# A change to a kernel

A Trainium2 kernel in raw Bass. Each change is traced through the code before it is run; then its result is given, and at the end why.

## The inputs

From the reference program:

~~~python
D_MODEL = 1024
BATCH = 1
SEQ = 256
DEPTH = 2
HEAD_DIM = 64
SWA_Q_HEADS = 8
SWA_KV_HEADS = 2
SWA_WINDOW = 128
MOBA_HEADS = 8
MOBA_BLOCK = 256
MOBA_TOPK = 3
MOBA_Q_CHUNK = 32
D_FF = 4 * D_MODEL
ROPE_THETA = 10000.0
NORM_EPS = 1e-6
NEG_INF = -1e30
SWA_Q_W = SWA_Q_HEADS * HEAD_DIM
SWA_KV_W = SWA_KV_HEADS * HEAD_DIM
MOBA_W = MOBA_HEADS * HEAD_DIM
IN_SPLITS = [SWA_Q_W, SWA_KV_W, SWA_KV_W, MOBA_W, MOBA_W, MOBA_W, D_MODEL, D_MODEL]
IN_W = int(sum(IN_SPLITS))
IN_OFFSETS = [int(o) for o in np.cumsum(IN_SPLITS)[:-1]]
_gather_bh = jax.vmap(jax.vmap(_take_blocks))
GRID_W = 64
CTX_LEN = 256
EPS = 1e-6
N_MIXERS = 3
POOL_SLOT, ATTN_SLOT, SGU_SLOT = 0, 1, 2
N_POOL_LAYERS = len(range(POOL_SLOT, DEPTH, N_MIXERS))
N_ATTN_LAYERS = len(range(ATTN_SLOT, DEPTH, N_MIXERS))
N_SGU_LAYERS = len(range(SGU_SLOT, DEPTH, N_MIXERS))
CTX_LAST_READER = max([i for i in range(DEPTH) if i % N_MIXERS == ATTN_SLOT], default=-1)
POOL_WINDOWS = (2, 4, 8, 16)
def setup_inputs(seed=0):
    out = dict(first_inputs(seed))
    for name, value in second_inputs(seed + 1).items():
        if name != "x":
            out[name + "_2"] = value
    return out
def setup_inputs(seed=0):
    import zlib
    import numpy as np
    out = dict(_drawn_inputs(seed))
    spreads = {}
    factors = {'rms_mix': 7.011,
     'q_norm_swa': 8.0,
     'k_norm_swa': 8.0,
     'q_norm_moba': 8.0,
     'k_norm_moba': 8.0,
     'swa_sinks': 8.0,
     'ctx_2': 3.568,
     'norm1_g_2': 8.0,
     'norm2_g_2': 5.165,
     'pool_b_2': 7.707,
     'pool_ls_2': 8.0,
     'attn_qg_2': 8.0,
     'attn_kg_2': 8.0,
     'moe_brg_2': 21.959,
     'moe_bre_2': 8.0}
    for name, (base, spread) in spreads.items():
        noise = np.random.default_rng([zlib.crc32(name.encode()), seed]).standard_normal(out[name].shape)
        drawn = base * np.exp(spread * noise) if base else spread * noise
        out[name] = __import__('jax').numpy.asarray(drawn.astype(out[name].dtype))
    for name, factor in factors.items():
        out[name] = (out[name] * factor).astype(out[name].dtype)
    return out
~~~

## The kernel

This version passes the check below. Parts that the changes do not touch are left out, as marked.

~~~python
from contextlib import ExitStack
from itertools import islice
import numpy as np
import concourse.bass as bass
from concourse import mybir
F32 = mybir.dt.float32
F32R = mybir.dt.float32r
I32 = mybir.dt.int32
ALU = mybir.AluOpType
ACT = mybir.ActivationFunctionType
AX = mybir.AxisListType
P = 128
D = 1024
DT = D // P
S = 256
S2 = 512
# ... lines 17 to 24 left out
SCALE = HD ** -0.5
# ... lines 26 to 29 left out
LAYER = 57
POOL_UNIT = 2 * LAYER
N_GROUP = 4
IN_GROUP = N_EXP // N_GROUP
# ... lines 34 to 36 left out
MOE0 = POOL_UNIT + 1
QKV = MOE0 + SLOTS[0] + 1
ATT = QKV + 6
WO = ATT + 16
MOE1 = WO + 4
# ... lines 42 to 112 left out
class Signal:
    def __init__(self, sem, step=1):
        self.sem, self.step, self.value, self.values = sem, step, 0, {}
    def on(self, *name):
        self.value += self.step
        assert self.values.get(name, self.value) == self.value, name
        self.values[name] = self.value
        return self.sem, self.step
    def at(self, *name):
        return self.sem, self.values.get(name, 0)
# ... lines 123 to 131 left out
    def wait_ge(self, sem, value):
        assert value > 0
        if self.seen.get(id(sem), 0) < value:
            self.seen[id(sem)] = value
            self.engine.wait_ge(sem, value)
# ... lines 137 to 174 left out
def weight_units(a):
    units = {}
    for l in range(2):
        g = LAYER * l
# ... lines 179 to 184 left out
        for i, (what, q, j) in enumerate(mlp_order()):
            units[g + 25 + i] = [(0, DT, unit_of(a["w_up"][l], 0, q * D + j * UC) if what == "up" else
                                  unit_of(a["w_down"][l], q * DT, j * UC))]
    units[POOL_UNIT] = [(0, DT, unit_of(a["pool_w_2"][0].rearrange("g c d -> (g c) d"), 0, 0))]
    for i, j in enumerate((4, 5, 0, 1, 2, 3)):
        units[QKV + i] = [(0, DT, unit_of(a["attn_wqkv_2"][0], 0, j * UC))]
    for j in range(4):
        units[WO + j] = [(0, DT, unit_of(a["attn_wo_2"][0], 0, j * UC))]
# ... lines 193 to 200 left out
def loading_order():
# ... lines 202 to 205 left out
    order, sent, due, step = [(-1, item) for item in (*alone[:7], ("w", 0), alone[7])], 8, 8.0, -1
    behind = iter(products)
    pace = [0.6] * 9 + [0.0] * 8 + [0.5] * 4 + [1.15] * 4 + [1.0] * 4 + [0.86] * 28
    for u in range(POOL_UNIT + 1):
        due = min(due + pace[u], 48) if u < LAYER else due + (0.5 if u < LAYER + 9 else 0.62 if u > LAYER + 23 else 0)
        want = min(len(alone), int(due + 1e-6))
        order += [(step, item) for item in alone[sent:want]]
        sent = max(sent, want)
        order += [(u - 3, item) for item in islice(behind, PRODUCT_STEPS.count(u - 3))]
        step = max(step, u - 2)
        if u:
            order.append((step, ("w", u)))
        if u >= 2:
            step = u - 1
    assert sent == len(alone)
    for slot in range(SLOTS[0]):
        order += [(MOE0, ("g", 0, slot)), (MOE0, ("u", 0, slot))]
    last = iter(mods[early:])
    for step, u, pairs in ((QKV - 1, QKV, 0), (QKV - 1, QKV + 1, 0), (QKV, QKV + 2, 2), (QKV + 1, QKV + 3, 2),
# ... lines 225 to 232 stand in the diff
def conditions(layer, chunk):
    if layer < 2:
        return [(0, layer)]
    return [(1, layer)] + ([(2, layer + 2)] if layer == 2 or chunk < 2 else [])
class ModTable:
    def __init__(self, order):
        steps = range(-1, MOE1 + 1)
        self.feeds, self.rows, self.cols, self.products = ({step: [] for step in steps} for _ in range(4))
        self.acc, self.before, self.last, self.previous = {}, {}, {}, {}
        self.batches, self.batch_of = [], {}
        holder, taken, close, waiting = [None] * ACCS, 0, {}, []
        for p, (step, item) in enumerate(order):
            if item[0] in ("w", "mod"):
                self.feeds[step].append((p, item))
# ... lines 247 to 249 left out
            if leading(item):
                if (chunk, pair) == (0, 3):
                    self.rows[step].append(len(self.batches))
                    self.cols[step].append(len(self.batches))
                    self.batches.append([(0, 1), (0, 0)])
                continue
            if two_fold(item):
                self.products[step].append((p, item))
                if pair == 3:
                    assert not waiting and step % LAYER not in (*range(8, 17), 24, 55, 56)
                    batch = [(row, chunk) for _, row in conditions(layer, chunk)]
                    self.rows[step].append(len(self.batches))
                    self.cols[step + 1].append(len(self.batches))
# ... lines 263 to 267 left out
            for n, (_, row) in enumerate(conditions(layer, chunk)):
                key = row, chunk
                if pair == 0:
                    before = holder[taken % ACCS]
                    self.acc[key], self.before[key] = taken % ACCS, before
                    assert before is None or close.get(before, MOE1) <= step, (key, before, step)
                    holder[taken % ACCS] = key
                    taken += 1
                if pair < 3:
                    continue
                self.last[key] = p, n
                waiting.append(key)
                if len(waiting) < 2 and key not in ((0, 2), (0, 5)):
                    continue
                done = WO - 1 if step >= MOE0 else min(step + (3 if step % LAYER < 9 else 2), POOL_UNIT)
                done = done if step >= 0 else -1
                while done not in (-1, POOL_UNIT) and (
                        self.rows[done] or done < POOL_UNIT and 8 <= done % LAYER <= 16):
                    done += 1
                batch = len(self.batches)
                self.rows[done].append(batch)
                self.cols[done if self.at_once(done) else done + 1].append(batch)
                for old in waiting:
                    close[old], self.batch_of[old] = done, batch
                self.batches.append(waiting)
                waiting = []
        assert not waiting
    @staticmethod
    def at_once(step):
        return step in (-1, POOL_UNIT) or step < POOL_UNIT and step % LAYER == 24
def build(nc, a, out):
    with ExitStack() as ctx:
        at = [-(-nc.sbuf_base // 64) * 64]
        def sb(name, shape, dt=F32, offset=None):
            size = 4 * int(np.prod(shape[1:]))
            if offset is None:
                offset = at[0]
                at[0] += -(-size // 64) * 64
                assert at[0] <= nc.sbuf_usable_end, (name, at[0], nc.sbuf_usable_end)
            return nc.alloc_sbuf_tensor_at(name, shape, dt, offset=offset), offset
        raw, _ = sb("raw", [P, RAW_SLOTS, UNIT])
        w_hi, w_hi_at = sb("w_hi", [P, SPLIT_SLOTS, DT, UC], F32R)
        w_lo, w_lo_at = sb("w_lo", [P, SPLIT_SLOTS, DT, UC], F32R)
        x, _ = sb("x", [P, DT, S2])
        h_hi2, big1 = sb("h_hi2", [P, DT, S2], F32R)
        h_lo2, _ = sb("h_lo2", [P, DT, S2], F32R)
        h_hi1, _ = sb("h_hi1", [P, DT, S], F32R, offset=big1)
        h_lo1, _ = sb("h_lo1", [P, DT, S], F32R, offset=big1 + 8192)
        att_room, _ = sb("att_room", [P, 8, D], F32, offset=big1)
        gate_tanh, _ = sb("gate_tanh", [P, 16, S], F32, offset=big1 + 16384)
        u_hi2, big2 = sb("u_hi2", [P, DT, S2], F32R)
        u_lo2, _ = sb("u_lo2", [P, DT, S2], F32R)
# ... lines 320 to 325 left out
        k_att, _ = sb("k_att", [P, 4, S2], F32, offset=big2 + 24576)
# ... lines 327 to 341 left out
        h_all = [sb("h_all0", [P, DT, S2], F32, offset=big2)[0], sb("h_all1", [P, DT, S], F32, offset=big2)[0]]
# ... lines 343 to 375 left out
        stats, _ = sb("stats", [P, 16, 12])
# ... lines 377 to 381 left out
        h_dram = [nc.dram_tensor(f"h_rows{i}", [S2 // (i + 1), D], F32).ap() for i in range(2)]
        y_dram = [nc.dram_tensor(f"y_rows{i}", [(TILES[i] - 1) * P + 1, D], F32).ap() for i in range(2)]
        psum = ctx.enter_context(nc.psum_tensor("psum", [P, 8, 512], F32))
        def signal(name, step=1):
            return Signal(ctx.enter_context(nc.semaphore(name)), step)
# ... lines 387 to 400 left out
        multiplied, turned, summed, scored, weighed = (signal(n) for n in (
            "multiplied", "turned", "summed", "scored", "weighed"))
        w_rounded, copied, rounded, root, expd = (signal(n) for n in (
            "w_rounded", "copied", "rounded", "root", "expd"))
        w_rest, mod_v, mod_col, added, rest, shaped, stat, routed = (signal(n) for n in (
            "w_rest", "mod_v", "mod_col", "added", "rest", "shaped", "stat", "routed"))
        pooled = signal("pooled")
        signals = [*in_raw, *in_rows, *in_tokens, in_ident, in_cst, in_pos, in_small, in_masks, in_window, in_rope,
                   *stored, *in_h_row, *in_down, *in_raw_over, *in_down_over, h_kept, *y_kept, no_row, *in_y_tok, multiplied,
                   turned, summed, scored, weighed, w_rounded, copied, rounded, root, expd, w_rest, mod_v, mod_col, added, rest, shaped, stat, routed,
                   pooled]
# ... lines 412 to 427 left out
        order = loading_order()
        table = ModTable(order)
        ring_of = {item: p % RAW_SLOTS for p, (_, item) in enumerate(order)}
        place_of = {item: p for p, (_, item) in enumerate(order)}
# ... lines 432 to 466 left out
        paired = {table.batches.index([(row, item[2]) for _, row in conditions(item[1], item[2])]): p
                  for p, (_, item) in enumerate(order) if two_fold(item) and item[3] == 3}
        last_lead = order.index((-1, ("mod", 0, 0, 3)))
# ... lines 470 to 481 left out
        def head2(h):
            r = slice(HD * (h % 2), HD * (h % 2) + HD)
            kv = h // 4
            return (q_att[r, h // 2, :], k_att[r, kv, :], head_rows(0, h),
                    lambda kt: vv[:, kt, kv * HD:(kv + 1) * HD])
# ... lines 487 to 507 left out
        def split_slot(g):
            return g % SPLIT_SLOTS if g <= POOL_UNIT else (g - QKV if g < ATT else g - WO + 6) % SPLIT_SLOTS
        def split_before(g):
            if g <= POOL_UNIT:
# ... lines 512 to 514 left out
            return (g - SPLIT_SLOTS,) if g < ATT else ((QKV + 3, QKV + 4, QKV + 5, WO)[g - WO],)
        def low_of(kind, layer, s, half):
            return pooled.at("low", kind, layer, half) if s == 0 else w_rest.at(kind, layer, s, 1)
# ... lines 518 to 529 left out
        def emptied(p):
            gone = order[p - RAW_SLOTS][1]
# ... lines 532 to 537 left out
            if gone[2] == 0:
                return [(w_rounded, gone), (pooled, ("low", *gone[:2], 1))]
# ... lines 540 to 545 left out
        def sync_program(e):
            for v, name in enumerate(("c", "c_2", "c_ctx_2")):
# ... lines 548 to 550 left out
            for p, (_, item) in enumerate(order):
# ... lines 552 to 559 left out
                if kind in ("w", "mod") or item[2] < N_EXP:
# ... lines 561 to 563 left out
                    if kind == "w":
                        dst = raw[:, slot, :].rearrange("p (k c) -> p k c", c=UC)
                        for part, (k0, k, src) in enumerate(units[item[1]]):
                            last = part == len(units[item[1]]) - 1
                            e.dma_start(dst[:, k0:k0 + k, :], src).then_inc(
                                *in_raw[slot].on(p, "all" if last else part))
# ... lines 570 to 591 left out
        def tensor_program(e):
            freed = {}
            def claim(b):
                for sig, name in freed.pop(b, ()):
                    e.wait_ge(*sig.at(*name))
            def mm(o, lhs, rhs, start, stop):
                return e.matmul(o, lhs, rhs, start=start, stop=stop, skip_group_check=True)
# ... lines 599 to 602 left out
            def sum_rows(n):
                claim(7)
                e.wait_ge(*in_cst.at("cst"))
                for row, chunk in table.batches[n]:
                    e.wait_ge(*mod_v.at(*table.last[row, chunk], 1))
                for i, key in enumerate(table.batches[n]):
# ... lines 609 to 650 left out
            def close(g):
# ... lines 652 to 654 left out
                for n in table.rows[g]:
# ... lines 656 to 658 left out
                    if g == POOL_UNIT:
# ... lines 660 to 662 left out
            def close_norm(g):
                for n in table.rows[g]:
                    sum_cols(n)
            def product(g, b, n, hi, lo, hi_ready, lo_ready):
# ... lines 667 to 685 left out
                if not 9 <= g % LAYER < 17:
# ... lines 687 to 692 left out
            def sum_pair(stage, t, first, n):
                e.wait_ge(*pooled.at("sq", stage, t))
# ... lines 695 to 785 left out
            def key_scale(l, j):
                b = AUX["ms", j]
                claim(b)
                e.wait_ge(*stat.at("rstd", l, j))
# ... lines 790 to 794 left out
                d.then_inc(*turned.on("scale", l, j))
# ... lines 796 to 803 left out
            def keys_twice(l):
                e.wait_ge(*pooled.at("qk", l, 0))
                for i, dup in enumerate((C_DUP0, C_DUP1)):
# ... lines 807 to 822 left out
            def attention1(l):
                g0 = LAYER * l + 9
                hi_ready, lo_ready = h_ready(("a", l))
                after(l, 9)
                for k in range(10):
                    if k < 8:
                        for h in (2 * k, 2 * k + 1):
                            claim(2 + h % 2)
                            qj, kj = head1(h)[3:5]
                            e.wait_ge(*pooled.at("qk", l, qj))
                            if kj[0] == "kd":
                                e.wait_ge(*copied.at("kd", l, kj[1]))
                            else:
                                e.wait_ge(*pooled.at("qk", l, kj[1]))
                        for qt, n in ((0, P), (1, S)):
                            for h in (2 * k, 2 * k + 1):
                                q, keys = head1(h)[:2]
                                d = mm(psum[:, 2 + h % 2, SPANS[qt]], q[:, qt * P:(qt + 1) * P], keys[:, 0:n], True, True)
                                if qt:
                                    d.then_inc(*scored.on(l, h))
                                    freed[2 + h % 2] = [(stat, ("mask", l, h))]
                        product(g0 + k, GATE_BANKS[k % 2], S, h_hi1, h_lo1, hi_ready, lo_ready)
                        freed[GATE_BANKS[k % 2]] = [(copied, ("gate", l, k))]
                    if 1 <= k <= 8:
                        for h in (2 * k - 2, 2 * k - 1):
                            b = 4 + h % 2
                            claim(b)
                            e.wait_ge(*stat.at("p", l, h))
                            for j, (qt, kt) in enumerate(BLOCKS):
                                first = SPANS[qt].start + kt * P
# ... lines 853 to 875 left out
            def layer(l):
                g0 = LAYER * l
# ... lines 878 to 916 left out
                close_norm(g0 + 24)
# ... lines 918 to 921 left out
                n = S if l == 0 else S2
                for i, (what, g, j) in enumerate(mlp):
# ... lines 924 to 942 left out
            stage, g = ("p", 0), POOL_UNIT
# ... lines 944 to 972 left out
            for t in range(DT):
# ... lines 974 to 988 left out
                if t % 2 and t > 1:
                    sum_pair(stage, t - 3, t == 3, S2)
            idle(4, 2)
            sum_pair(stage, 6, False, S2)
            norm(stage)
            def moe(layer):
# ... lines 995 to 1093 left out
                def downs(s):
                    at_, first, last = s % 2, s % IN_GROUP == 0, s % IN_GROUP == IN_GROUP - 1
# ... lines 1096 to 1115 left out
                    for c in range(2):
                        d = mm(psum[:, 5 + c, :], ut_hi[:, at_, 0, :], dn_low0[:, at_, 0, c * 512:(c + 1) * 512], False, last)
# ... lines 1118 to 1152 left out
                if layer == 0:
                    for t in (0, 2, 4):
                        sum_pair(("q", 0), t, t == 0, S2)
                    idle(0, 1)
                    sum_pair(("q", 0), 6, False, S2)
# ... lines 1158 to 1187 left out
            product(QKV, 0, S2, h_hi2, h_lo2, hi_ready, lo_ready)
            freed[0], freed[1] = [(copied, ("n2k", 0))], [(copied, ("n2k", 1))]
            product(QKV + 1, 2, S2, h_hi2, h_lo2, hi_ready, lo_ready)
# ... lines 1191 to 1199 left out
            for j in range(4):
# ... lines 1201 to 1203 left out
                if j == 0:
                    for m in range(2):
                        b = 4 + m
                        claim(b)
                        e.wait_ge(*stat.at("rstd2k", m))
# ... lines 1209 to 1230 left out
                if j == 3:
                    for m in range(2):
                        for i, dup in enumerate((C_DUP0, C_DUP1)):
                            b = (0, 1, 4, 5)[2 * m + i]
                            claim(b)
                            e.wait_ge(*pooled.at("k2", m))
                            e.wait_ge(*shaped.at("k2", m))
                            mm(psum[:, b, :], cst[:, dup:dup + P], tbuf(2 * m), True, True).then_inc(
                                *turned.on("kd2", m, i))
                            freed[b] = [(copied, ("kd2", m, i))]
                if j >= 1:
                    queries2(j - 1)
            queries2(3)
            def turn_p2(h):
                claim(4)
                claim(5)
                e.wait_ge(*stat.at("p", 2, h))
                o = psum[:, 4:6, :].rearrange("p b c -> p (b c)")
                for j in range(8):
                    kt, qt = j // 2, j % 2
                    d = e.transpose(o[:, j * P:(j + 1) * P], att_room[:, h % 4, qt * S2 + kt * P:qt * S2 + (kt + 1) * P],
                                    ident)
                d.then_inc(*turned.on("p", 2, h))
# ... lines 1254 to 1275 stand in the diff
                    claim(b)
                    for h in (2 * pair, 2 * pair + 1):
                        e.wait_ge(*copied.at("pt", 2, h))
                        e.wait_ge(*copied.at("v2t", h // 8))
                    for kt in range(4):
                        for h in (2 * pair, 2 * pair + 1):
                            base, v = HD * (h % 2), head2(h)[3]
                            d = mm(psum[base:base + HD, b, 0:S], v(kt), att_room[:, 4 + h % 4, kt * S:(kt + 1) * S],
                                   kt == 0, kt == 3)
# ... lines 1285 to 1290 stand in the diff
                product(WO + j, j, S, u_hi1, u_lo1, lambda k: e.wait_ge(*rounded.at("o", 2, k)),
                        lambda k: e.wait_ge(*rest.at("o", 2, k)))
                freed[j] = [(added, ("wo", 0, 2 * j + 1))]
                if j:
                    sum_pair(stage, 2 * j - 2, j == 1, S)
            idle(4, 2)
            sum_pair(stage, 6, False, S)
            norm(stage)
            moe(1)
        def scalar_program(e):
            taken = set()
            def mod_rows_out(g):
                for n in table.rows[g]:
                    if n in taken:
                        continue
                    taken.add(n)
                    w = 32 * 2 * len(table.batches[n])
                    e.wait_ge(*(summed.at("pair", paired[n]) if n in paired else summed.at("rows", n)))
                    if n:
                        e.wait_ge(*summed.at("cols", n - 1))
                    e.activation(mod_rows[0:w, :], psum[0:w, 7, :], ACT.Copy).then_inc(*copied.on("mod_rows", n))
            def feed(g, items=None):
                if g >= 1:
                    mod_rows_out(g - 1)
# ... lines 1315 to 1348 left out
            def norm_root(stage):
                n = S * len(NORMS[stage][0])
                e.wait_ge(*turned.at("sq", stage, 6))
                e.activation(rstd_col[:, 0:n // P], psum[:, 6, 0:n // P], ACT.Sqrt, bias=eps).then_inc(
                    *root.on("norm", stage))
            def modulate(stage, t):
                sets, chunk, hi, _ = NORMS[stage]
                for i, row in enumerate(sets):
# ... lines 1357 to 1360 left out
                    e.activation(o, tmp[:, t % 4, c], ACT.Identity, bias=column(row, chunk, t)).then_inc(
# ... lines 1362 to 1374 left out
            e.activation(cond_t[:], cvec, ACT.Tanh, scale=0.5).then_inc(*copied.on("cond"))
            for layer_ in range(2):
                for i, (name, n) in enumerate((("rms_mix", 8), ("rms_mlp", 8), ("b_ada", 48))):
# ... lines 1378 to 1387 left out
            mod_rows_out(-1)
            def project(l, j):
                g = LAYER * l + j
# ... lines 1391 to 1393 left out
                if j >= 4:
# ... lines 1395 to 1397 left out
                    e.wait_ge(*pooled.at("qk", l, before))
                if kind in ("q", "k"):
                    e.activation(tbuf(A), src, ACT.Square).then_inc(*copied.on("sq", l, j))
                if kind in ("q", "k"):
                    e.wait_ge(*copied.at("par", 3))
                    e.activation(tbuf(B), src, ACT.Copy, scale=small_gain(gain_row(l, j))).then_inc(
                        *copied.on("n", l, j))
                if kind == "kv":
                    e.activation(tmp[:, A, S:512], src[:, 0:S], ACT.Square).then_inc(*copied.on("sq", l, j))
                    e.wait_ge(*copied.at("par", 3))
                    e.activation(tmp[:, B, 0:S], src[:, 0:S], ACT.Copy, scale=small_gain(gain_row(l, j))).then_inc(
# ... lines 1409 to 1414 left out
            def roots(l, j):
                kind = JOBS[j]
                B = 2 * (j % 4) + 1
                if kind == "q":
                    e.wait_ge(*turned.at("ms", l, j))
                    e.activation(head_rstd[:, FIRST[j], 0:8], psum[:, AUX["ms", j], 0:8], ACT.Sqrt, bias=eps_scaled,
                                 scale=SCALE ** -2).then_inc(*root.on("r", l, j))
                elif kind in ("k", "kv"):
                    w = 8 if kind == "k" else 4
                    e.wait_ge(*turned.at("ms", l, j))
                    e.activation(head_rstd[:, FIRST[j], 0:w], psum[:, AUX["ms", j], 0:w], ACT.Sqrt, bias=eps).then_inc(
# ... lines 1426 to 1434 left out
            def layer(l):
                g0 = LAYER * l
# ... lines 1437 to 1456 left out
                for k in range(10):
                    if 1 <= k <= 8:
                        gate(l, k - 1)
                    if k < 8:
                        feed(g0 + 9 + k)
                        for h in (2 * k, 2 * k + 1):
                            st = stats[:, h, :]
                            e.wait_ge(*stat.at("neg", l, h))
                            for qt in range(2):
                                d = e.activation(tbuf(h % 4)[:, SPANS[qt]], tbuf(h % 4)[:, SPANS[qt]], ACT.Exp,
                                                 bias=st[:, 2 + qt:3 + qt], accum_out=st[:, 4 + qt:5 + qt])
                                if qt == 0 or h < 8:
                                    d.then_inc(*expd.on(l, h, qt))
                            if h < 8:
                                e.activation(st[:, 6:8], st[:, 2:4], ACT.Exp,
                                             bias=sink[:, 8 * l + h:8 * l + h + 1]).then_inc(*expd.on(l, h))
                            else:
                                d.then_inc(*expd.on(l, h))
                    if 1 <= k <= 8:
                        for h in (2 * k - 2, 2 * k - 1):
# ... lines 1477 to 1479 left out
                            elif h < 2:
                                e.wait_ge(*pooled.at("qk", l, 6))
# ... lines 1482 to 1485 left out
                    if k >= 2:
                        pair_hi(l, k - 2)
                stage = ("m", l)
                for j in range(9):
                    if 1 <= j <= 4:
                        e.wait_ge(*shaped.at("ysum", l, j - 1))
                        c = slice(2 * (j - 1), 2 * j)
                        e.activation(h_hi1[:, c, :], tbuf(2 * ((j - 1) % 2)).rearrange("p (m n) -> p m n", n=S),
                                     ACT.Copy, scale=0.5).then_inc(*rounded.on("mix", l, j - 1))
# ... lines 1495 to 1499 left out
                mod_rows_out(g0 + 24)
# ... lines 1501 to 1504 left out
                n = S if l == 0 else S2
                ups = [i for i, m in enumerate(mlp) if m[0] == "up"]
# ... lines 1507 to 1531 left out
            def pair_hi(l, j):
                b = (1, 6)[j % 2] if l < 2 else 6 + j % 2
                e.wait_ge(*weighed.at(l, 2 * j + 1))
                e.activation(u_hi1[:, j, :], psum[:, b, 0:S], ACT.Copy).then_inc(*rounded.on("o", l, j))
            def gate(l, j):
                e.wait_ge(*multiplied.at(LAYER * l + 9 + j))
                e.activation(gate_tanh[:, 2 * j:2 * j + 2, :], psum[:, GATE_BANKS[j % 2], :].rearrange("p (m n) -> p m n", n=S),
                             ACT.Tanh, scale=0.5).then_inc(*copied.on("gate", l, j))
# ... lines 1540 to 1546 left out
            stage, g0 = ("p", 0), POOL_UNIT
# ... lines 1548 to 1552 left out
            for t in range(DT):
                modulate(stage, t)
                if t == 2:
                    mod_rows_out(POOL_UNIT - 1)
# ... lines 1557 to 1560 left out
            for t in range(4):
                for set_ in range(2):
                    c = slice(set_ * S, (set_ + 1) * S)
                    e.activation(x[:, t, c], x[:, t, c], ACT.Identity, bias=gain[:, set_, t:t + 1]).then_inc(
                        *copied.on("x_bias", t, set_))
            pool_out(1)
            e.wait_ge(*multiplied.at(POOL_UNIT))
            mod_rows_out(POOL_UNIT)
            stage = ("e", 0)
            for t in range(DT):
                square(stage, t, S2)
# ... lines 1572 to 1576 left out
            def moe(layer):
# ... lines 1578 to 1593 left out
                e.activation(ROUTE[layer]["eg"], ROUTE[layer]["d4"], ACT.Exp).then_inc(*expd.on("group", layer))
                if layer == 1:
                    e.wait_ge(*multiplied.at(WO + 3))
# ... lines 1597 to 1599 left out
                e.activation(ROUTE[layer]["ex"], ROUTE[layer]["dm"], ACT.Exp).then_inc(*expd.on("pair", layer))
# ... lines 1601 to 1619 left out
                for s in range(slots):
                    t, c = s // IN_GROUP, s % IN_GROUP
                    e.wait_ge(*multiplied.at("gu", layer, s))
                    e.activation(tmp[:, s % 2, 0:UC], psum[:, 2 + s % 2, 0:UC], ACT.Tanh, scale=0.5).then_inc(
# ... lines 1624 to 1648 left out
                if layer == 0:
                    for t in range(DT):
                        square(("q", 0), t, S2)
# ... lines 1652 to 1663 left out
            for m in range(2):
                e.activation(tbuf(2 * m + 1), psum[:, m, :], ACT.Copy, scale=small_gain(9)).then_inc(*copied.on("n2k", m))
            feed(g0 + 1)
            for m in range(2):
                e.wait_ge(*turned.at("ms2k", m))
                e.activation(head_rstd[:, 8 + 2 * m, 0:8], psum[:, 4 + m, 0:8], ACT.Sqrt, bias=eps).then_inc(
# ... lines 1670 to 1674 left out
            def queries2(j):
# ... lines 1676 to 1681 left out
                elif j >= 2:
                    e.wait_ge(*pooled.at("q2", j - 2))
                e.activation(tbuf(A), src, ACT.Square).then_inc(*copied.on("sq2q", j))
                e.activation(tbuf(B), src, ACT.Copy, scale=small_gain(8)).then_inc(*copied.on("n2q", j))
            def roots2(j):
                e.wait_ge(*turned.at("ms2q", j))
                e.activation(head_rstd[:, 2 * j, 0:8], psum[:, 6, 0:8], ACT.Sqrt, bias=eps_scaled,
                             scale=SCALE ** -2).then_inc(*root.on("r2q", j))
# ... lines 1690 to 1701 left out
            queries2(3)
            for m in range(2):
                for i in range(2):
                    e.wait_ge(*turned.at("kd2", m, i))
                    e.activation(k_att[:, 2 * m + i, :], psum[:, (0, 1, 4, 5)[2 * m + i], :], ACT.Copy).then_inc(
                        *copied.on("kd2", m, i))
            roots2(2)
            roots2(3)
            def turned2(h):
                e.wait_ge(*turned.at("p", 2, h))
                if h >= 4:
# ... lines 1713 to 1735 stand in the diff
                    e.wait_ge(*multiplied.at(WO))
                    round_expert("g", 1, 0)
                if j == 3:
                    round_expert("u", 1, 0)
                if j:
                    square(("e", 1), 2 * j - 2, S)
                    square(("e", 1), 2 * j - 1, S)
            square(("e", 1), 6, S)
            square(("e", 1), 7, S)
            norm_root(("e", 1))
            moe(1)
        def vector_program(e):
            closed = set()
            serial = [0]
            def columns(g):
                if g in closed:
                    return
                closed.add(g)
                for n in table.cols[g]:
                    e.wait_ge(*summed.at("cols", n))
                    w = len(table.batches[n])
                    sums = psum[:, 7, 0:8 * w].rearrange("p (t n h) -> p n h t", n=w, h=2)
                    for i, (row, chunk) in enumerate(table.batches[n]):
                        column_of(sums[:, i], row, chunk)
            def column_of(sums, row, chunk):
# ... lines 1761 to 1764 left out
                bias = par[:, layer // 2, base + 16 + chunk * DT:base + 16 + (chunk + 1) * DT]
                e.wait_ge(*copied.at("par", layer // 2))
                if chunk not in (1, 4):
                    e.scalar_tensor_tensor(out=by_half(col), in0=sums, scalar=float(D), in1=by_half(bias), op0=ALU.mult,
                                           op1=ALU.add).then_inc(*mod_col.on(row, chunk))
                    return
                e.scalar_tensor_tensor(out=by_half(col), in0=sums, scalar=float(D), in1=by_half(bias), op0=ALU.mult,
# ... lines 1772 to 1776 left out
            def feed(g, items=None):
                if g >= 0:
                    columns(g - 1)
                for p, item in (table.feeds[g] if items is None else items):
# ... lines 1781 to 1795 left out
                    for n, (which, row) in enumerate(conditions(layer, chunk)):
# ... lines 1797 to 1826 left out
            def modulate(stage):
                sets, chunk, hi, lo = NORMS[stage]
                for t in range(DT + 1):
                    if t < DT:
                        for i, row in enumerate(sets):
# ... lines 1832 to 1841 left out
                    if t and lo is not None:
                        for i, row in enumerate(sets):
# ... lines 1844 to 1849 left out
            def inverse_root(l, j):
                e.wait_ge(*root.at("r", l, j))
                r_col = head_rstd[:, FIRST[j], 0:4 if JOBS[j] == "kv" else 8]
                e.reciprocal(r_col, r_col).then_inc(*stat.on("rstd", l, j))
            def key_norm(l, j):
                w = 512 if JOBS[j] == "k" else S
                b = tmp[:, 2 * (j % 4) + 1, 0:w]
                e.wait_ge(*turned.at("scale", l, j))
# ... lines 1858 to 1914 left out
            def normalise(l, h):
                st = stats[:, h, :]
                e.wait_ge(*(expd.at(l, h) if l < 2 else expd.at(l, h, 1)))
                if l < 2 and h < 8:
                    e.tensor_tensor(st[:, 4:6], st[:, 4:6], st[:, 6:8], ALU.add).then_inc(*stat.on("den", l, h))
                    e.wait_ge(*stat.at("den", l, h))
                e.reciprocal(st[:, 8:10], st[:, 4:6]).then_inc(*stat.on("inv", l, h))
                e.wait_ge(*stat.at("inv", l, h))
                for qt in range(2):
                    p_ = att_room[:, h % 4, qt * S2:(qt + 1) * S2] if l == 2 else tbuf(h % 4)[:, SPANS[qt]]
                    d = e.tensor_scalar(p_, p_, st[:, 8 + qt:9 + qt], None, ALU.mult)
                d.then_inc(*stat.on("p", l, h))
# ... lines 1927 to 1946 left out
            def layer(l):
                g0 = LAYER * l
# ... lines 1949 to 1966 left out
                for k in range(11):
                    if k < 8:
                        for h in (2 * k, 2 * k + 1):
                            st, row_scale, qj = stats[:, h, :], head1(h)[2], head1(h)[3]
                            p_, mask = tbuf(h % 4), masks[:, 1 if h < 8 else 0, :]
                            e.wait_ge(*scored.at(l, h))
                            e.wait_ge(*in_masks.at("masks"))
                            e.wait_ge(*stat.at("rstd", l, qj))
                            if h >= 4:
                                e.wait_ge(*turned.at("p", l, h - 4))
                            elif h < 2:
                                e.wait_ge(*turned.at("v", l, 8, 1))
                                e.wait_ge(*pooled.at("qk", l, 4))
                            else:
                                e.wait_ge(*pooled.at("qk", l, 5))
                            for qt in range(2):
                                d = e.scalar_tensor_tensor(out=p_[:, SPANS[qt]], in0=psum[:, 2 + h % 2, SPANS[qt]],
                                                           scalar=row_scale[:, qt:qt + 1], in1=mask[:, SPANS[qt]],
                                                           op0=ALU.mult, op1=ALU.add)
                            d.then_inc(*stat.on("mask", l, h))
                            e.wait_ge(*stat.at("mask", l, h))
                            for qt in range(2):
                                d = e.tensor_reduce(st[:, qt:qt + 1], p_[:, SPANS[qt]], AX.X, ALU.max)
                            d.then_inc(*stat.on("max", l, h))
                            e.wait_ge(*stat.at("max", l, h))
                            if h < 8:
                                e.wait_ge(*in_small.at("all"))
                                e.tensor_scalar(st[:, 2:4], st[:, 0:2], sink[:, 8 * l + h:8 * l + h + 1], -1.0, ALU.max,
                                                ALU.mult).then_inc(*stat.on("neg", l, h))
                            else:
                                e.tensor_scalar(st[:, 2:4], st[:, 0:2], -1.0, None, ALU.mult).then_inc(
                                    *stat.on("neg", l, h))
                        feed(g0 + 9 + k)
                        for h in (2 * k, 2 * k + 1):
                            normalise(l, h)
                    if k >= 3:
                        pair_lo(l, k - 3)
                for j in range(9):
                    if 1 <= j <= 4:
# ... lines 2006 to 2008 left out
                        for part, y in enumerate((ya, yb)):
# ... lines 2010 to 2032 left out
                ups = [i for i, m in enumerate(mlp) if m[0] == "up"]
# ... lines 2034 to 2062 left out
            for i, row in enumerate((2, 4)):
# ... lines 2064 to 2069 left out
            feed(POOL_UNIT)
            for pair in range(2):
                for i in (1, 3):
                    if (pair, i) == (1, 3):
                        e.wait_ge(*multiplied.at(POOL_UNIT))
# ... lines 2075 to 2078 left out
            columns(POOL_UNIT)
            for t in range(DT):
                e.wait_ge(*turned.at("win", t))
                e.wait_ge(*shaped.at("ls", 1))
                for i in range(2):
                    c = slice(i * S, (i + 1) * S)
                    e.wait_ge(*(copied.at("x_bias", t, i) if t < DT // 2 else pooled.at("x_bias", i)))
# ... lines 2086 to 2089 left out
            def route(layer):
# ... lines 2091 to 2097 left out
                def first_of_max(values, d, at_, one, least, iota, shape):
# ... lines 2099 to 2102 left out
                    then(e.tensor_reduce, least, at_, AX.X, ALU.min)
# ... lines 2104 to 2110 left out
                then(e.tensor_reduce, v["m4"], v["gl"], AX.X, ALU.max)
# ... lines 2112 to 2138 left out
                then(e.tensor_reduce, v["before"], v["low"], AX.X, ALU.add)
# ... lines 2140 to 2150 left out
                then(e.tensor_reduce, v["pos"], v["at_row"], AX.X, ALU.add)
# ... lines 2152 to 2172 left out
                then(e.tensor_reduce, v["m1"], v["el"], AX.X, ALU.max)
# ... lines 2174 to 2184 left out
                then(e.tensor_reduce, v["m2"], v["el"], AX.X, ALU.max)
# ... lines 2186 to 2191 left out
                e.wait_ge(*expd.at("group", layer))
                then(e.tensor_reduce, v["sg"], v["eg"], AX.X, ALU.add)
# ... lines 2194 to 2199 left out
                then(e.tensor_reduce, v["over"], v["who"], AX.X, ALU.add)
                e.wait_ge(*expd.at("pair", layer))
# ... lines 2202 to 2220 left out
                then(e.tensor_reduce, v["mine4"], v["all16"].rearrange("p i (g c) -> p i c g", c=4), AX.X, ALU.add)
# ... lines 2222 to 2230 left out
            def moe(layer):
# ... lines 2232 to 2273 left out
                for t in range(DT):
# ... lines 2275 to 2278 left out
                    for i, row in enumerate(rows_of_sets):
# ... lines 2280 to 2291 left out
            for m in range(2):
                r_col = head_rstd[:, 8 + 2 * m, 0:8]
                e.wait_ge(*root.at("r2k", m))
                e.reciprocal(r_col, r_col).then_inc(*stat.on("rstd2k", m))
# ... lines 2296 to 2308 left out
            def queries2(j):
                A = 6 if j % 2 == 0 else 4
                wide = lambda ap: ap.rearrange("p (m n) -> p m n", n=S)
                r_col = head_rstd[:, 2 * j, 0:8]
                e.wait_ge(*root.at("r2q", j))
                e.reciprocal(r_col, r_col).then_inc(*stat.on("rstd2", j))
                e.wait_ge(*turned.at("rot2q", j))
                e.tensor_tensor(wide(tbuf(A)), wide(psum[:, 7, :]), spread(rope_tab[:, 1, :], 1, [P, 2, S]),
                                ALU.mult).then_inc(*shaped.on("sin2q", j))
            queries2(0)
            feed(QKV + 4)
            queries2(1)
            feed(QKV + 5)
# ... lines 2322 to 2339 stand in the diff
                    feed(ATT + 2 * k)
            for j in range(5):
                if j:
                    columns(WO)
                    e.wait_ge(*multiplied.at(WO + j - 1))
                    for m in range(2):
                        t = 2 * (j - 1) + m
                        add_x(psum[:, j - 1, m * S:(m + 1) * S], 3, 2, t, 0).then_inc(*added.on("wo", 0, t))
                if j < 4:
                    feed(WO + j)
            columns(WO + 3)
            norm_scale(("e", 1))
            moe(1)
        def pool_program(e):
            def square_pair(stage, t):
# ... lines 2355 to 2358 left out
                e.tensor_tensor(o, o, tbuf(4 + (t + 1) % 4, n), ALU.add).then_inc(*pooled.on("sq", stage, t))
            def rotate(l, j):
# ... lines 2361 to 2367 left out
                e.tensor_tensor(wide(b_), wide(b_), spread(rope_tab[:, 0, :], 1, [P, m, S]), ALU.mult).then_inc(
                    *pooled.on("cos", l, j))
                e.wait_ge(*shaped.at("sin", l, j))
                e.wait_ge(*pooled.at("cos", l, j))
                e.tensor_tensor(o, b_, a_, ALU.add).then_inc(*pooled.on("qk", l, j))
# ... lines 2373 to 2380 left out
            for half in range(2):
                c = slice(half * HD, (half + 1) * HD)
                for j, name in enumerate(("q_norm_swa", "k_norm_swa", "q_norm_moba", "k_norm_moba")):
                    e.dma_start(rows[2 * j:2 * j + 2, 3, c], a[name]).then_inc(*in_rows[3].on(name, half))
                for j, name in enumerate(("attn_qg_2", "attn_kg_2")):
# ... lines 2386 to 2408 left out
            def layer(l):
                g0 = LAYER * l
# ... lines 2411 to 2433 left out
            for set_ in range(2):
                part = x[:, DT // 2:, set_ * S:(set_ + 1) * S]
                e.tensor_tensor(part, part, spread(gain[:, set_, DT // 2:], 2, [P, DT // 2, S]), ALU.add).then_inc(
                    *pooled.on("x_bias", set_))
# ... lines 2438 to 2441 left out
            def moe(layer):
                T, slots = 2 * len(NORMS["e", layer][0]), SLOTS[layer]
                def split_first(kind):
                    e.wait_ge(*w_rounded.at(kind, layer, 0))
                    src = raw[:, ring_of[kind, layer, 0], :].rearrange("p (k c) -> p k c", c=UC)
                    for half in range(2):
                        k = slice(half * DT // 2, (half + 1) * DT // 2)
                        e.tensor_tensor(gate_up(1, 0, kind == "u")[:, k], src[:, k],
                                        plain(gate_up(0, 0, kind == "u")[:, k]), ALU.subtract).then_inc(
                            *pooled.on("low", kind, layer, half))
# ... lines 2452 to 2500 left out
            def rotate_keys(m):
# ... lines 2502 to 2504 left out
                e.tensor_tensor(b_, b_, rope_tab[:, 0, :], ALU.mult).then_inc(*pooled.on("cos2k", m))
                e.wait_ge(*shaped.at("sin2k", m))
                e.wait_ge(*pooled.at("cos2k", m))
                e.tensor_tensor(tmp[:, 2 * m, 0:S], tmp[:, 2 * m, 0:S], b_, ALU.add).then_inc(*pooled.on("k2", m))
            def rotate_queries(j):
# ... lines 2510 to 2512 left out
                e.tensor_tensor(wide(tbuf(B)), wide(tbuf(B)), spread(rope_tab[:, 0, :], 1, [P, 2, S]),
                                ALU.mult).then_inc(*pooled.on("cos2q", j))
                e.wait_ge(*shaped.at("sin2q", j))
                e.wait_ge(*pooled.at("cos2q", j))
                e.tensor_tensor(flat2(q_att[:, 2 * j:2 * j + 2, :]), tbuf(A), tbuf(B), ALU.add).then_inc(
                    *pooled.on("q2", j))
# ... lines 2519 to 2563 left out
~~~

## The check

Each version is built for the chip and then run in the instruction-level simulator with its race detector on. The run must end, and the outputs must be finite and agree with the reference within bounds. A version can fail by a data race, a semaphore race, a deadlock, NaN or inf, wrong values, a read of memory that it has not written, or a refusal by the build. The simulator fills memory that was never written with NaN and refuses most reads of bytes that still belong to an earlier tile. The race detector takes semaphore waits and drains, with what follows from them, as order. Queue order serves between TensorE's matmuls and transposes, except in the row-tile case below; on another engine it does not order a compute instruction's write after an earlier compute instruction's read, whatever the distance. It also counts as data races, when nothing orders them, two engines on one PSUM bank and 32-partition quadrant, reads included; two matmuls from different row tiles of one tiling mode into one bank and quadrant; and two Pool instructions in which different Q7 cores both read or both write the same 16 partitions, the cores being counted from each operand's start partition. A wait on an engine's compute instruction covers its earlier compute instructions. Most reads of SBUF or PSUM bytes last written under another tensor's name are refused, padding included.

## Change 1, to the kernel above

~~~diff
--- before.py
+++ after.py
@@ -225,8 +225,11 @@
                            (QKV + 2, QKV + 4, 2), (QKV + 3, QKV + 5, 2), (QKV + 4, WO, 1), (QKV + 5, WO + 1, 1)):
         order.append((step, ("w", u)))
         order += [(step, item) for item in islice(last, pairs)]
-    order += [(ATT + 2 * i, item) for i, item in enumerate(last)]
-    order += [(WO, ("w", WO + 2)), (WO + 1, ("w", WO + 3))]
+    order += [(WO, item) for item in islice(last, 2)]
+    order += [(WO, ("w", WO + 2))]
+    order += [(WO + 1, item) for item in islice(last, 2)]
+    order += [(WO + 1, ("w", WO + 3))]
+    order += [(WO + 2, item) for item in last]
     for slot in range(SLOTS[1]):
         order += [(MOE1, ("g", 1, slot)), (MOE1, ("u", 1, slot))]
     return order
@@ -1254,22 +1257,18 @@
                 freed[4] = freed[5] = [(copied, ("pt", 2, h))]
             for k in range(10):
                 if k < 8:
-                    for h in (2 * k, 2 * k + 1):
-                        claim(2 * (h % 2))
-                        claim(2 * (h % 2) + 1)
-                        e.wait_ge(*pooled.at("q2", h // 4))
-                        e.wait_ge(*copied.at("kd2", h // 8, h // 4 % 2))
                     for qt in range(2):
                         for h in (2 * k, 2 * k + 1):
                             q, keys, _, _ = head2(h)
-                            b = 2 * (h % 2)
-                            d = mm(psum[:, b + qt, :], q[:, qt * P:(qt + 1) * P], keys, True, True)
-                            if qt:
-                                d.then_inc(*scored.on(2, h))
-                                freed[b] = freed[b + 1] = [(expd, (2, h, 1))]
+                            b = 2 * (h % 2) + qt
+                            claim(b)
+                            e.wait_ge(*pooled.at("q2", h // 4))
+                            e.wait_ge(*copied.at("kd2", h // 8, h // 4 % 2))
+                            mm(psum[:, b, :], q[:, qt * P:(qt + 1) * P], keys, True, True).then_inc(
+                                *scored.on(2, h, qt))
+                            freed[b] = [(expd, (2, h, qt))]
                 if 1 <= k <= 8:
                     turn_p2(2 * k - 2)
-                    turn_p2(2 * k - 1)
                 if k >= 2:
                     pair = k - 2
                     b = 6 + pair % 2
@@ -1285,6 +1284,8 @@
                             if kt == 3:
                                 d.then_inc(*weighed.on(2, h))
                     freed[b] = [(rest, ("o", 2, pair))]
+                if 1 <= k <= 8:
+                    turn_p2(2 * k - 1)
             stage = ("e", 1)
             close(WO - 1)
             for j in range(4):
@@ -1713,23 +1714,26 @@
                     e.wait_ge(*weighed.at(2, h - 4))
                 e.activation(att_room[:, 4 + h % 4, :], psum[:, 4:6, :].rearrange("p b c -> p (b c)"), ACT.Copy).then_inc(
                     *copied.on("pt", 2, h))
+            def weights2(k, qt):
+                for h in (2 * k, 2 * k + 1):
+                    st, scale = stats[:, h, :], head2(h)[2]
+                    e.wait_ge(*stat.at("neg", 2, h, qt))
+                    if h >= 4:
+                        e.wait_ge(*turned.at("p", 2, h - 4))
+                    e.activation(att_room[:, h % 4, qt * S2:(qt + 1) * S2], psum[:, 2 * (h % 2) + qt, :], ACT.Exp,
+                                 bias=st[:, 2 + qt:3 + qt], scale=scale[:, qt:qt + 1],
+                                 accum_out=st[:, 4 + qt:5 + qt]).then_inc(*expd.on(2, h, qt))
             for k in range(10):
+                if k < 8:
+                    weights2(k, 0)
                 if 1 <= k <= 8:
                     turned2(2 * k - 2)
                 if k < 8:
-                    for h in (2 * k, 2 * k + 1):
-                        st, scale = stats[:, h, :], head2(h)[2]
-                        e.wait_ge(*stat.at("neg", 2, h))
-                        if h >= 4:
-                            e.wait_ge(*turned.at("p", 2, h - 4))
-                        for qt in range(2):
-                            e.activation(att_room[:, h % 4, qt * S2:(qt + 1) * S2], psum[:, 2 * (h % 2) + qt, :], ACT.Exp,
-                                         bias=st[:, 2 + qt:3 + qt], scale=scale[:, qt:qt + 1],
-                                         accum_out=st[:, 4 + qt:5 + qt]).then_inc(*expd.on(2, h, qt))
+                    weights2(k, 1)
+                if k >= 2:
+                    pair_hi(2, k - 2)
                 if 1 <= k <= 8:
                     turned2(2 * k - 1)
-                if k >= 2:
-                    pair_hi(2, k - 2)
             for j in range(4):
                 feed(WO + j)
                 if j == 2:
@@ -2322,18 +2326,21 @@
             queries2(2)
             queries2(3)
             for k in range(11):
-                if 1 <= k <= 8:
-                    for h in (2 * k - 2, 2 * k - 1):
-                        normalise(2, h)
-                if k < 8:
-                    for h in (2 * k, 2 * k + 1):
-                        st, b = stats[:, h, :], 2 * (h % 2)
-                        e.wait_ge(*scored.at(2, h))
-                        e.tensor_reduce(st[:, 0:2], psum[:, b:b + 2, :], AX.X, ALU.max).then_inc(*stat.on("max", 2, h))
-                        e.wait_ge(*stat.at("max", 2, h))
-                        e.wait_ge(*stat.at("rstd2", h // 4))
-                        e.scalar_tensor_tensor(out=st[:, 2:4], in0=st[:, 0:2], scalar=-1.0, in1=head2(h)[2], op0=ALU.mult,
-                                               op1=ALU.mult).then_inc(*stat.on("neg", 2, h))
+                for qt in range(2):
+                    if 1 <= k <= 8:
+                        normalise(2, 2 * k - 2 + qt)
+                    if k < 8:
+                        for h in (2 * k, 2 * k + 1):
+                            e.wait_ge(*scored.at(2, h, qt))
+                            e.tensor_reduce(stats[:, h, qt:qt + 1], psum[:, 2 * (h % 2) + qt, :], AX.X, ALU.max).then_inc(
+                                *stat.on("max", 2, h, qt))
+                        for h in (2 * k, 2 * k + 1):
+                            st = stats[:, h, :]
+                            e.wait_ge(*stat.at("max", 2, h, qt))
+                            e.wait_ge(*stat.at("rstd2", h // 4))
+                            e.scalar_tensor_tensor(out=st[:, 2 + qt:3 + qt], in0=st[:, qt:qt + 1], scalar=-1.0,
+                                                   in1=head2(h)[2][:, qt:qt + 1], op0=ALU.mult, op1=ALU.mult).then_inc(
+                                *stat.on("neg", 2, h, qt))
                 if k >= 3:
                     pair_lo(2, k - 3)
                 if k < 8:
~~~

### Trace

1. Hunks in order.
- loading_order: the items left in `last` move from steps ATT, ATT+2, ... to WO (two), WO+1 (two) and WO+2 (the rest), mixed with weights WO+2 and WO+3.
- Tensor attention loop: score matmuls claim, signal and free banks 0-3 one at a time. `turn_p2(2k-1)` moves behind the value products of pair k-2.
- Scalar: the exps are split by qt in `weights2`; `pair_hi` moves ahead of `turned2(2k-1)`.
- Vector: max and neg are done per qt, with one `normalise` in front of each qt.

2. Score names. Writers are now `scored.on(2, h, qt)` and `stat.on("neg", 2, h, qt)`; the printed readers are `scored.at(2, h, qt)` and `stat.at("neg", 2, h, qt)`. `normalise(2, h)` waits `expd.at(l, h, 1)`, still produced. The names match in every printed line.

3. Do the score banks race? Take k=0: h=0 uses banks 0,1 and h=1 uses banks 2,3. The matmul writes bank b, vector reduces after `scored`, and scalar reads after `neg`, which follows `max`. At k=1 the matmul on bank b claims `expd (2, h, qt)`, which follows both readers. Even heads are row tile 0 and odd heads row tile 64, in different banks, so no bank sees two row tiles. The last trip leaves banks 0-3 freed by (14,0), (14,1), (15,0), (15,1), matching the banks of WO..WO+3.

4. Do the statistics race? Vector writes column qt, waits `max` for that h and qt, then writes column 2+qt. Scalar reads 2+qt after `neg` and writes 4+qt. `normalise` waits for the qt=1 exp; qt=0 precedes it on the same engine, and the wait covers it. Closed.

5. Attention order at k=5. Tensor: scores 10,11; turn 8; pair 3 (heads 6,7); turn 9. Scalar: exp qt0 of 10,11; pt 8; exp qt1; pair_hi 3; pt 9. Vector: normalise 8; neg qt0; normalise 9; neg qt1; pair_lo 2.
Turn 8 claims pt 7, done at scalar k=4. Exp qt0 of 11 needs turn 7, done at the end of tensor k=4. Pair 3 needs pt 6 and pt 7, both from scalar k=4, and bank 7 freed by `rest` of pair 1, vector k=4. Turn 9 claims pt 8, issued before pair_hi 3. Pt 9 needs weighed 5, from tensor k=4. No cycle. At k=8 turn 15 comes after pair 6, at k=9 pair 7 closes; fine as well.

6. Is att_room reused early? Pt 8 writes slot 4+0 after `weighed.at(2, 4)`; pair 3 reads slots 6 and 7. The exp of head 10 writes slot 2 after turn 6. Closed.

7. Now the moved modulation items. How many are in play? The counts in the QKV tuples are 0,0,2,2,2,2,1,1 = 10. The new tail is 2, 2, rest. `mods` and `early` are left out, but the use is visible: `add_x(..., 3, 2, t, 0)` after WO needs row 3 chunk 2, and the ("e",1) stage and moe(1) come later. Layer 3, chunks 2 to 5, four pairs each, is 16 items: 10 in QKV and 6 left, which also fits within the eight slots ATT+2k. The six left are chunk 3 pairs 2,3 and chunk 5 pairs 0..3. In the new order chunk 3 ends at WO, chunk 5 pairs 0,1 come at WO+1, and pairs 2,3 at WO+2.

8. When does the table close their batches? `conditions(3, chunk)` gives only row 3 for chunk >= 2, so batch A is {(3,2),(3,4)} and batch B is {(3,3),(3,5)}. The rule is unchanged: `done = WO - 1 if step >= MOE0`, moved up by one only while `self.rows[done]` is occupied. A takes WO-1 and B takes WO. The step of B's last item, formerly in ATT (before WO-1), is now WO+2, yet `done` does not follow it. The holder assertion checks only a previous owner's close against a start step, so it does not refuse this.

9. What does closing B at WO wait for? `sum_rows` does `e.wait_ge(*mod_v.at(*table.last[row, chunk], 1))`, so it needs vector's handling of chunk 5 pair 3. Vector processes it in `feed(WO + 2)`, through `table.feeds[g]`. In the vector loop that feed stands at j=2, behind `e.wait_ge(*multiplied.at(WO + j - 1))` = multiplied(WO+1).

10. Can multiplied(WO+1) happen first? Scalar runs `feed(WO + j)`; at j=1 its first act is `mod_rows_out(g - 1)` = rows of WO, which is batch B: `summed.at("rows", n)`. That waits for tensor's sum_rows of B, hence for vector's feed(WO+2). Only after it does scalar's feed(WO+1) treat the weight fed at WO+1.

11. Which weight is fed at WO+1? It is WO+3; WO+1 itself is fed at QKV+5. So scalar's block does not by itself withhold weight WO+1, a correction to the likely reading of step 10. The cycle must be sought on tensor. The body of `product` is partly left out, and where close(WO) is called is not printed. Batch B is in rows[WO], and close(WO-1) stands before product WO; by the same numbering close(WO) belongs at product WO, ahead of product WO+1's completion. Then tensor waits mod_v of feed(WO+2), vector waits multiplied(WO+1), and that product sits behind tensor's wait.

12. Does a later close(WO) escape? If it came after product WO+1, vector could pass j=2 and feed the items. `cols[done + 1]` puts B's columns at WO+1, and vector calls `columns(WO+1)` at the start of `feed(WO + 2)`, before the items of that feed: `if g >= 0: columns(g - 1)`. That waits `summed.at("cols", n)` for B, whose rows need the mod_v values made later in the same feed. Vector waits for its own later instruction. This cycle holds wherever tensor closes B, with B at WO.
If there were one batch only, at WO-1, `columns(WO)` at j=1 would precede feed(WO+2), the same cycle. A third batch at WO+1 would escape, but the chunk count gives two.

13. Forecast. The attention reordering closes; its riskiest part, turn 9 behind pair 3, is closed by pt 8 coming before pair_hi 3. The moved items do not close: vector's `columns(WO+1)` stands before the instructions it depends on. This is met on every schedule, so a deadlock is expected, subject to the unseen `mods` list.

Verdict before the run: it deadlocks (chance of passing: 14 in 100).

### Result

The version deadlocked.

~~~text
DeadlockException: Deadlock detected!
simulate(): machine quiescent with 28 timeline(s) still parked — deadlock:
  core 0 I-10464: parked on SemWait { wait: SyncWait { sync_type: semaphore, id: 151, ant_name: Some("mod_v"), wait_mode: sem_ge_imm, wait_value: Some(208), wait_reg: None }, receive_overhead_ns: 29 }
  core 0 I-13619: parked on SemWait { wait: SyncWait { sync_type: semaphore, id: 142, ant_name: Some("summed"), wait_mode: sem_ge_imm, wait_value: Some(46), wait_reg: None }, receive_overhead_ns: 8 }
  core 0 I-16882: parked on SemWait { wait: SyncWait { sync_type: semaphore, id: 145, ant_name: Some("w_rounded"), wait_mode: sem_ge_imm, wait_value: Some(237), wait_reg: None }, receive_overhead_ns: 7 }
[cut]
~~~

## Trying a fix

Steps 8 to 10 found it: batch B closes at WO, before its WO+2 products. Likely tensor's sum_rows waits mod_v 208, scalar's mod_rows_out summed 46, vector's feed(WO+1) w_rounded 237; the list is cut. Closing must follow the last item's step, so done is the right place.

~~~diff
--- before.py
+++ after.py
@@ -283,5 +283,5 @@
                 if len(waiting) < 2 and key not in ((0, 2), (0, 5)):
                     continue
-                done = WO - 1 if step >= MOE0 else min(step + (3 if step % LAYER < 9 else 2), POOL_UNIT)
+                done = max(WO - 1, step) if step >= MOE0 else min(step + (3 if step % LAYER < 9 else 2), POOL_UNIT)
                 done = done if step >= 0 else -1
                 while done not in (-1, POOL_UNIT) and (
~~~

The batch of chunks 2 and 4 stays at WO-1. The last one takes rows WO+2 and columns WO+3: vector feeds it after multiplied(WO+1), scalar copies its rows in feed(WO+3), and vector's columns(WO+3) precedes norm_scale. No printed wait closes a cycle. The risk lies in the left-out bodies of product and close, which must sum the columns at WO+3, and in ring or bank waits that the deadlock hid. Chance of passing: 77 in 100.

The patched version passed the check.

The pass confirms that closing the last batch no earlier than its last item's step cures the deadlock in the simulator; the patched version was not run on a chip. It adds no order beyond that and gives up no part of the change. That chunks 2 and 4 stay at WO-1 and the last batch had closed at WO rests on the left-out `mods` and `early`; the pass does not settle it. The engines named for the three waits are likewise a reading.

## Why change 1 failed

A batch's row sum, the copy of its rows and the read of its columns must not stand in front of work that the feed of its last item waits for. In this code, closing the batch no earlier than the step of that feed keeps to this. The fixed `WO - 1` honoured this while the tail was fed at `ATT + 2 * i`, before WO - 1.

The waits are real semaphore waits in the program, so a chip would hang too (not run).

The trace in hindsight. The deadlock was foreseen from its real cause. Step 8 decided it: `done` "does not follow" the item's step, and step 9 placed the missing `mod_v` in `feed(WO + 2)`.

Step 11 is false in "The cycle must be sought on tensor". `feed(WO + 1)` carries weight WO + 3, and the scalar engine rounds it only after `mod_rows_out(WO)`. The vector engine thus stops there at the latest, before `multiplied(WO+1)` or the `columns(WO+1)` of steps 12 and 13. The printed `w_rounded` wait fits this route. For the same reason "This is met on every schedule" in step 13 is false: the vector engine never reaches `columns(WO+1)`.

The sixteen items of step 7, the two batches of step 8 and the place of close(WO) in step 11 rest on left-out lines. The runs confirm a batch closed too early, but not whether at WO - 1 or WO. The patched version keeps the attention reordering, so its closure in steps 3 to 6 stands in the simulator.

To carry over. When feed items move to later steps, recompute the step at which a table closes their batch. Then check that no in-order engine meets this close, its copy or its column read in front of work that the last item's feed needs.
